# A change to a kernel

A Trainium2 kernel in Tile for eight cores. Each change is traced through the code before it is run; then its result is given, and at the end why.

## The inputs

From the reference program:

~~~python
D_MODEL = 1024
BATCH = 1
SEQ = 256
DEPTH = 2
PLE_DIM = 256
N_HEADS = 16
HEAD_DIM = 64
ATT_DIM = N_HEADS * HEAD_DIM
NSA_KV_HEADS = 4
NSA_KV_DIM = NSA_KV_HEADS * HEAD_DIM
CMP_BLOCK = 32
CMP_STRIDE = 16
CMP_HIDDEN = 256
SEL_BLOCK = 64
SEL_TOPN = 16
WINDOW = 512
NSA_Q_BLOCK = 64
NSA_PROJ = ATT_DIM + 6 * NSA_KV_DIM + 3 * N_HEADS
MOBA_KV_HEADS = 4
MOBA_KV_DIM = MOBA_KV_HEADS * HEAD_DIM
MOBA_BLOCK = 256
MOBA_TOPK = 3
MOBA_Q_BLOCK = 16
N_GROUPS = 4
EXPERTS_PER_GROUP = 8
N_EXPERTS = N_GROUPS * EXPERTS_PER_GROUP
TOPK_IN_GROUP = 2
D_EXPERT = 128
NORM_EPS = 1e-6
FORCED_SCORE = 1e9
kernel_name = 'hybrid_nsa_moba_yoco_hmoe'
~~~

## The kernel

This version passes the check below. Parts that the changes do not touch are left out, as marked.

~~~python
import numpy as np
import ml_dtypes
import concourse.bass as bass
from concourse import mybir
BF = mybir.dt.bfloat16
F32 = mybir.dt.float32
A = mybir.AluOpType
ACT = mybir.ActivationFunctionType
X = mybir.AxisListType.X
GROUPS = [list(range(8))]
CORES = ("core_a", "core_b", "hbm")
NEG = -1e30
# ... lines 13 to 15 left out
def input_shard_spec():
    moe = (None, CORES, None, None)
# ... lines 18 to 28 left out
def consts():
    k = np.arange(128)
    ident = np.eye(128, dtype=np.float32)
# ... lines 32 to 34 left out
    blk = np.zeros((128, 128))
# ... lines 36 to 45 left out
    kaug = np.zeros((33, 2, 256))
    for b in range(2):
        kaug[b, b] = 1
# ... lines 49 to 52 left out
    kaug = np.concatenate([kaug.reshape(33, 512), kc], axis=1).astype(bf)
    qaug = np.zeros((8, 33, 2, 256), dtype=bf)
    for core in range(8):
        for h in range(2):
            r = SLOPES[core * 2 + h]
            for i in range(3):
                p = np.float32(r).astype(bf)
                qaug[core, 2 + i, h] = p
# ... lines 61 to 65 left out
    return c, kaug, qaug.reshape(8 * 33, 512), sel.reshape(8 * 32, 512)
def kernel(tc, ins, outs):
    nc = tc.nc
    with (
        tc.sbuf_pool(name="sb", bufs=1) as sb,
# ... lines 71 to 77 stand in the diff
        self.sb, self.wk, self.psp = sb, wk, psp
    def T(self, name, shape, dt=BF, tag=None):
        return self.sb.tile(shape, dt, name=name, tag=tag or name)
    def W(self, tag, shape, dt=F32, bufs=2):
        return self.wk.tile(shape, dt, tag=tag, name=tag, bufs=bufs)
    def P(self, shape, dt=F32, big=False):
        if big:
            return self.psp.tile(shape, dt, tag="big", name="big", bufs=2)
        return self.psp.tile(shape, dt, tag="mm", name="mm", bufs=4)
    def mm(self, out, l, r, start, stop):
        self.nc.tensor.matmul(out, l, r, start=start, stop=stop, skip_group_check=True)
    def gather(self, out, in_, **pat):
        tc = self.tc
        with tc.collective(replica_groups=GROUPS, shared_outs=[out], sems=1) as cc:
            inc = cc.remote_dma_broadcast_einops(out, in_, remote_sem=cc.sems[0], **pat)
# ... lines 93 to 120 stand in the diff
        pid = self.pid = nc.partition_id()
        c, kaug, qaug, sel = consts()
        q, q3 = nc.sync, nc.gpsimd
# ... lines 124 to 129 stand in the diff
        self.ident, self.ones, self.blk = call[:, 0:128], call[:, 128:256], call[:, 256:384]
        self.mask, self.maskT = call[:, 384:512], call[:, 512:640]
        self.cmT, self.cm = call[:, 640:896], call[:, 896:928]
# ... lines 133 to 176 stand in the diff
            q.dma_start(out=out, in_=wi[:, bass.ds(c0, n)].rearrange("(k p) f -> p k f", p=128))
        self.wq = T("wq", [128, 8, 128])
        self.wkk = T("wkk", [128, 8, 128])
        self.wcc = T("wcc", [128, 8, 128])
# ... lines 181 to 183 left out
        sect(self.wq[:, :, 0:128], pid * 128, 128)
        self.w1 = []
        for n in ("k", "v"):
            w = T("w1" + n, [128, 8, 256])
            q.dma_start(out=w[:], in_=ins[f"a_c{n}_w1"][0].rearrange("(c p) f -> p c f", p=128))
# ... lines 189 to 198 stand in the diff
            q3.dma_start(out=w[:], in_=ins[f"a_c{n}_w2"][0].rearrange("(c p) f -> p c f", p=128))
            self.w2.append(w)
        self.xo = T("xo", [32, 1024])
        q3.dma_start(out=self.xo[:], in_=ins["x"][0, bass.ds(pid * 32, 32)])
# ... lines 203 to 218 stand in the diff
            self.brow.append(b)
# ... lines 220 to 242 stand in the diff
        src = (self.ins["a_w_out"] if i == 0 else self.ins["b_w_out"])[0].rearrange("(k p) f -> p k f", p=128)
        for k in range(lo, hi):
            self.load(self.wo[i][:, k], src[:, k], gate)
    def load_gu(self, i, lo, hi, gate=None):
        if lo == 0:
            self.wg[i] = self.T(f"wg{i}", [128, 4, 8, 128], tag="wg")
            self.wu[i] = self.T(f"wu{i}", [128, 4, 8, 128], tag="wu")
        for e in range(lo, hi):
            for w, n in ((self.wg[i], "moe_w_gate"), (self.wu[i], "moe_w_up")):
                self.load(w[:, e].rearrange("p (a j) f -> p a (j f)", j=2), self.ins[n][i, e].rearrange("(a p j) f -> p a (j f)", a=4, j=2), gate)
    def load_wd(self, i, gate=None):
        self.wd[i] = self.T(f"wd{i}", [128, 4, 1024], tag="wd")
        for e in range(4):
            self.load(self.wd[i][:, e], self.ins["moe_w_down"][i, e], gate)
    def load_wpp(self, i, gate=None):
        self.wpp[i] = self.T(f"wpp{i}", [128, 2, 1024], tag="wpp")
# ... lines 259 to 261 left out
    def load_wpg(self, i, gate=None):
        self.wpg[i] = self.T(f"wpg{i}", [128, 8, 1024], tag="wpg")
# ... lines 264 to 266 left out
    def load_l1(self, gate=None):
        self.wqb = self.T("wqb", [128, 8, 128])
        self.load(self.wqb[:].rearrange("p (a j) f -> p a (j f)", j=2), self.ins["b_w_q"][0].rearrange("(a p j) f -> p a (j f)", a=4, j=2), gate)
        self.wkb = self.T("wkb", [128, 8, 128])
        g = self.pid // 2
        for lo in (0, 64):
# ... lines 273 to 275 left out
    def rsqrt(self, tag, ps, n, shape):
        l = self.W(tag + "l", shape)
        self.act(l[:], ps, ACT.Ln, bias=self.eps[:shape[0]], scale=1.0 / n)
        r = self.W(tag + "r", shape)
        self.act(r[:], l[:], ACT.Exp, scale=-0.5)
        return r
# ... lines 282 to 288 left out
    def resid(self, name, halves, square=True):
        nc = self.nc
        h = self.T(name, [128, 256], F32)
        sq = self.W("nsq", [128, 256], BF)
        for z, ps in enumerate(halves):
# ... lines 294 to 300 left out
    def sumsq(self, sq):
        ps = self.P([128, 32])
# ... lines 303 to 307 left out
    def layer0_in(self):
# ... lines 309 to 313 left out
        self.xnT = self.T("xnT", [128, 8, 256])
        self.act(junk[:], self.xs[:, 0], ACT.Square, accum_out=ss[:, 0:1])
        nc.vector.scalar_tensor_tensor(out=junk2[:], in0=self.xs[:, 1], scalar=1.0, in1=self.xs[:, 1], op0=A.mult, op1=A.mult, accum_out=ss[:, 1:2])
        for t in range(2):
            r = self.rsqrt("xr", ss[:, t:t + 1], 1024.0, [128, 1])
            nc.vector.tensor_scalar(out=xn[:, t], in0=self.xs[:, t], scalar1=r[:], scalar2=None, op0=A.mult)
            for hf in range(2):
                ps = self.P([128, 4, 128], BF)
# ... lines 322 to 324 left out
                if hf == 0:
                    nc.vector.tensor_tensor(
                        out=self.xnT[:, 0:4, t * 128:(t + 1) * 128], in0=ps[:],
                        in1=self.lmixf[:, 0:4].unsqueeze(2).to_broadcast([128, 4, 128]), op=A.mult)
                else:
                    for k in range(4):
                        self.act(self.xnT[:, 4 + k, t * 128:(t + 1) * 128], ps[:, k], ACT.Copy, scale=self.lmixf[:, 4 + k:5 + k])
    def own_x(self):
        nc = self.nc
        ps = self.P([128, 8, 32], BF)
        for a in range(4):
            for j in range(2):
# ... lines 337 to 351 stand in the diff
        for k in range(8):
            self.mm(psc[:], self.wcc[:, k], self.xnT[:, k], k == 0, k == 7)
        pp = self.P([128, 2, 8], BF)
        self.k2 = []
        for i in range(2):
            t2 = self.T(f"k2{i}", [128, 272])
            lo = 64 * i
            nc.tensor.transpose(pp[:, i], self.pos[i][:], self.ident[0:8, 0:8])
            nc.vector.memset(t2[:, 256:272], 0.0)
            nc.vector.tensor_copy(t2[:, 256:272:2], pp[:, i])
# ... lines 362 to 373 stand in the diff
        nc.vector.memset(self.va[:], 1.0)
        self.gate = self.T("gate", [128, 2, 6], F32)
        for t in range(2):
# ... lines 377 to 383 stand in the diff
        self.act(ge[:], gflat, ACT.Exp, scale=-1.0)
        nc.vector.tensor_scalar(out=ge[:], in0=ge[:], scalar1=1.0, scalar2=None, op0=A.add)
        nc.vector.reciprocal(gflat, ge[:])
    def compress_a(self):
        nc = self.nc
        ph = self.P([128, 4, 17])
        for i in range(2):
# ... lines 391 to 407 stand in the diff
        nc.vector.tensor_tensor(out=z[:], in0=two[:, 0, :, 0:15], in1=two[:, 1, :, 1:16], op=A.add)
        nc.vector.tensor_tensor(out=z[:], in0=z[:], in1=pb[:].unsqueeze(2).to_broadcast([128, 4, 15]), op=A.add)
        u = self.T("cu", [128, 4, 15], F32)
        nc.vector.tensor_tensor(out=u[:], in0=z[:], in1=z[:], op=A.mult)
        nc.vector.tensor_scalar(out=u[:], in0=u[:], scalar1=0.044715, scalar2=1.0, op0=A.mult, op1=A.add)
        nc.vector.tensor_tensor(out=u[:], in0=u[:], in1=z[:], op=A.mult)
        nc.vector.tensor_scalar(out=u[:], in0=u[:], scalar1=-50.0, scalar2=None, op0=A.max)
        self.act(u[:], u[:], ACT.Exp, scale=-2.0 * 0.7978845608028654)
        nc.vector.tensor_scalar(out=u[:], in0=u[:], scalar1=1.0, scalar2=None, op0=A.add)
        nc.vector.reciprocal(u[:], u[:])
        hid = self.T("chid", [128, 4, 15])
        nc.vector.tensor_tensor(out=hid[:], in0=u[:], in1=z[:], op=A.mult)
        pk = self.P([64, 15])
        for hb in range(2):
            self.mm(pk[:], self.w2[0][:, hb], hid[:, hb], hb == 0, hb == 1)
        sq = self.T("csq", [64, 15])
        self.act(sq[:], pk[:], ACT.Square)
        p2 = self.P([64, 15])
        self.mm(p2[:], self.blk[0:64, 0:64], sq[:], True, True)
        r = self.rsqrt("cr", p2[:], 64.0, [64, 15])
        nc.vector.scalar_tensor_tensor(out=self.kcTa[0:64, 0:15], in0=pk[:], scalar=self.hgf[0:64, 2:3], in1=r[:], op0=A.mult, op1=A.mult)
        pv = self.P([15, 64])
        for hb in range(2):
            self.mm(pv[:], hid[:, 2 + hb], self.w2[1][:, hb], hb == 0, hb == 1)
        self.vca = self.T("vca", [15, 65])
        nc.vector.memset(self.vca[:], 1.0)
        nc.vector.tensor_copy(self.vca[:, 0:64], pv[:])
    def set_max(self, qTa, m, row, nb, qt):
        nc = self.nc
        pm = self.P([128, 2, 128], BF)
        for h in range(2):
            nc.tensor.transpose(pm[row:row + nb, h], m[:, h, 0:nb], self.ident)
# ... lines 440 to 445 stand in the diff
            s = self.P([128, 2, nb, nk], big=(n * nk > 512))
            for h in range(2):
                for b in range(nb):
                    self.mm(s[:, h, b], qTa[:, h, qt * 128:qt * 128 + 128], kTa[:, b, 0:nk], True, False)
# ... lines 450 to 458 stand in the diff
            n = 2 * nb
            o = self.T(f"pt{tag}{kt}", [128, 2, nb, nq])
            s = self.P([128, 2, nb, nq], big=(n * nq > 512))
            for h in range(2):
                for b in range(nb):
                    self.mm(s[:, h, b], kTa[:, b, kt * 128:kt * 128 + 128], qTa[:, h, kt * 128:256], True, False)
                    self.mm(s[:, h, b, 0:128], self.ident, self.maskT, False, True)
                if n * nq > 512:
                    self.act(o[:, h], s[:, h], ACT.Exp)
            if n * nq <= 512:
# ... lines 469 to 478 stand in the diff
            for h in range(2):
                self.mm(sc[:, qt, h, 0:15], self.qTa[:, h, qt * 128:qt * 128 + 128], self.kcTa[:, 0:15], True, False)
                self.mm(sc[:, qt, h, 0:15], self.ident, self.cm[:, qt * 16:qt * 16 + 15], False, True)
        mc = self.W("mc", [128, 2, 2], F32)
# ... lines 483 to 543 stand in the diff
        halves = []
        for z in range(2):
            ps = self.P([128, 4, 32])
            for q in range(4):
                a, j = 2 * z + q // 2, q % 2
                for r in range(8):
                    self.mm(ps[:, q], self.wo[i][:, r, a * 256 + j:a * 256 + 256:2], oall[:, r], r == 0, r == 7)
            halves.append(ps[:].rearrange("p a b -> p (a b)"))
        self.resid(f"hm{i}", halves)
    def mulr(self, out, a, r):
        return self.nc.vector.tensor_tensor(out=out.rearrange("p (k t) -> p k t", k=8), in0=a.rearrange("p (k t) -> p k t", k=8),
                                     in1=r[:].unsqueeze(1).to_broadcast([128, 8, 32]), op=A.mult)
    def moe_in(self, i):
        nc = self.nc
        h = self.h
# ... lines 559 to 565 stand in the diff
        self.gather(xall[:].rearrange("p r k t -> p r (k t)"), hi[:], repeat="R p f -> S p R f")
        self.xall = xall
        xf = self.W("xff", [128, 256])
        self.mulr(xf[:], hg[:], r)
        lo = self.W("xlo", [128, 256], BF)
        nc.vector.tensor_tensor(out=lo[:], in0=xf[:], in1=hi[:], op=A.subtract)
        pr = self.P([32, 36])
        for k in range(8):
            self.mm(pr[:], hi[:, 32 * k:32 * k + 32], self.wr[i][:, k], k == 0, False)
# ... lines 575 to 607 left out
        call = self.T(f"cwall{i}", [32, 8, 32])
        self.gather(call[:], cwT[:], repeat="R p f -> S p R f")
        self.call = call
    def moe_gu(self, i, e):
        nc = self.nc
        xall = self.xall
        gu = self.P([128, 2, 256])
        for z, w in ((0, self.wg[i]), (1, self.wu[i])):
            for k in range(8):
                self.mm(gu[:, z].rearrange("p (r t) -> p r t", r=8), w[:, e, k], xall[:, :, k], k == 0, k == 7)
        t = self.W("mt", [128, 256])
        self.act(t[:], gu[:, 0], ACT.Tanh, scale=0.5)
        s = self.W("ms", [128, 256])
        nc.vector.scalar_tensor_tensor(out=s[:], in0=t[:], scalar=1.0, in1=gu[:, 0], op0=A.add, op1=A.mult)
        sv = self.T(f"ms2{i}{e}", [128, 256], tag=f"ms2{e}")
        nc.vector.tensor_tensor(out=sv[:], in0=s[:], in1=gu[:, 1], op=A.mult)
        return sv
    def moe_cb(self, i):
        cb = self.T(f"cb{i}", [128, 4, 256], tag="cb")
        for z in range(2):
            pc = self.P([128, 2, 256])
            for e in range(2):
                self.mm(pc[:, e], self.sel[:, 2 * z + e], self.call[:].rearrange("p r t -> p (r t)"), True, True)
            self.act(cb[:, 2 * z:2 * z + 2], pc[:], ACT.Copy)
        self.cb = cb
        self.y2 = [self.P([128, 4, 256], big=True) for _ in range(2)]
    def moe_down(self, i, e, sv):
        hd = self.T(f"hid{i}{e}", [128, 256], tag=f"hid{e}")
        self.nc.vector.tensor_tensor(out=hd[:], in0=sv[:], in1=self.cb[:, e], op=A.mult)
# ... lines 637 to 655 stand in the diff
            for q in range(2):
                o = y[:, :, 4 * z + 2 * q:4 * z + 2 * q + 2].rearrange("p r k t -> p k r t")
                src = self.y2[z][:, 2 * q:2 * q + 2].rearrange("p k (r t) -> p k r t", r=8)
                if q == 0:
                    self.ev_y = nc.vector.tensor_copy(o, src)
                else:
                    self.act(o, src, ACT.Copy)
        self.gather(yall[:], y[:].rearrange("p s k t -> p s (k t)"), rearrange="R p S f -> S p R f")
        self.yall = yall
    def moe_out(self, i):
        halves = []
        for z in range(2):
            ps = self.P([128, 128])
# ... lines 669 to 672 left out
    def ple_pre(self, i):
        nc = self.nc
        pt = self.P([128, 2, 32], BF)
# ... lines 676 to 679 left out
        ps = self.P([128, 8, 32])
        for a in range(4):
            for j in range(2):
                for k in range(2):
                    self.mm(ps[:, 2 * a + j], self.wpp[i][:, k, a * 256 + j:a * 256 + 256:2], pT[:, k], k == 0, k == 1)
        pp = self.T(f"pp{i}", [128, 256], F32)
        nc.vector.tensor_scalar(out=pp[:], in0=ps[:].rearrange("p a b -> p (a b)"), scalar1=0.5, scalar2=None, op0=A.mult)
        return pp
    def ple(self, i, pp):
        nc = self.nc
        h = self.h
# ... lines 691 to 697 stand in the diff
        sq = self.W("nsq", [128, 256], BF)
        for z in range(2):
            sl = slice(128 * z, 128 * z + 128)
            ps = self.P([128, 4, 32])
            for q in range(4):
                a, j = 2 * z + q // 2, q % 2
                for k in range(8):
                    self.mm(ps[:, q], self.wpg[i][:, k, a * 256 + j:a * 256 + 256:2], xp[:, 32 * k:32 * k + 32], k == 0, k == 7)
            t = self.W("pt", [128, 128])
            self.act(t[:], ps[:].rearrange("p a b -> p (a b)"), ACT.Tanh, scale=0.5)
            u = self.W("pu", [128, 128])
            nc.vector.scalar_tensor_tensor(out=u[:], in0=t[:], scalar=1.0, in1=pp[:, sl], op0=A.add, op1=A.mult)
            nc.vector.tensor_tensor(out=h3[:, sl], in0=u[:], in1=h[:, sl], op=A.add)
            if i == 0:
                nc.vector.tensor_tensor(out=sq[:, sl], in0=h3[:, sl], in1=h3[:, sl], op=A.mult)
        self.h = h3
        if i == 0:
            self.load_table("natural_log_exp_and_others")
# ... lines 716 to 721 stand in the diff
    def layer1_proj(self):
        nc = self.nc
        r = self.norm()
        hn = self.T("hn1", [128, 256])
# ... lines 726 to 748 stand in the diff
        for k in range(8):
            nc.tensor.transpose(ps[:, k], self.h[:, 32 * k:32 * k + 32], self.ident)
        nat = self.T("nat", [32, 4, 128, 2], tag="xn")
        for j in range(2):
            src = ps[:].rearrange("t (a j) p -> t a j p", j=2)[:, :, j]
            if j == 0:
                nc.vector.tensor_copy(nat[:, :, :, j], src)
            else:
                self.act(nat[:, :, :, j], src, ACT.Copy)
        fin = self.T("fin", [32, 8, 1024], tag="wo0")
        self.gather(fin[:], nat[:].rearrange("t a p j -> t (a p j)"), repeat="R p f -> S p R f")
# ... lines 760 to 780 stand in the diff
        self.load_wpp(0, self.ev_cw)
        self.load_wpg(0)
        self.moe(0)
# ... lines 784 to 795 stand in the diff
        self.moe_in(1)
        self.load_gu(1, 2, 4, self.ev_hi)
        self.load_wd(1)
        self.load_wpp(1, self.ev_cw)
        self.load_wpg(1)
        self.moe(1)
        pp1 = self.ple_pre(1)
        self.moe_out(1)
        self.ple(1, pp1)
        self.final()
~~~

## The check

Each version is built for the chip and then run in the instruction-level simulator with its race detector on. The run must end, and the outputs must be finite and agree with the reference within bounds. A version can fail by a data race, a semaphore race, a deadlock, NaN or inf, wrong values, a read of memory that it has not written, or a refusal by the build. The simulator fills memory that was never written with NaN and refuses most reads of bytes that still belong to an earlier tile. Tile gives a tile its slot at its first write; tiles of one tag take their slots in the order in which the code first writes them, while other ready work may be reordered; a deadlock over slots is found when the kernel is built.

## Change 1, to the kernel above

~~~diff
--- before.py
+++ after.py
@@ -71,7 +71,8 @@
         tc.sbuf_pool(name="wk", bufs=3) as wk,
         tc.psum_pool(name="ps", bufs=1) as psp,
     ):
-        Body(tc, nc, ins, outs, sb, wk, psp).run()
+        with tc.manual_schedule():
+            Body(tc, nc, ins, outs, sb, wk, psp).run()
 class Body:
     def __init__(self, tc, nc, ins, outs, sb, wk, psp):
         self.tc, self.nc, self.ins, self.outs = tc, nc, ins, outs
@@ -93,28 +94,19 @@
             cc.wait_inc(cc.sems[0], inc, acquire=[out])
     def act(self, out, in_, func, **kw):
         i = self.nc.scalar.activation(out, in_, func, **kw)
-        if func in (ACT.Ln, ACT.Tanh):
-            self.after(i, self.table, False)
-            self.users.append(i)
-        self.last_act = i
         return i
-    def after(self, a, b, sync=True):
+    def after(self, a, b):
         if a is None or b is None:
             return
-        c = mybir.DependencyClass.Sync if sync else mybir.DependencyClass.NoSync
-        self.tc.add_manual_dep(a.ins, b.ins.name, mybir.DependencyInfo(c, mybir.DependencyReason.DATA), reason="order")
-    def load_table(self, name, after=()):
-        t = self.nc.scalar.preload_act_table_set(name)
-        for u in list(self.users) + list(after):
-            self.after(t, u, False)
-        self.table, self.users = t, []
+        self.tc.add_manual_dep(a.ins, b.ins.name, mybir.DependencyInfo(mybir.DependencyClass.Sync, mybir.DependencyReason.DATA), reason="order")
+    def load_table(self, name):
+        self.nc.scalar.preload_act_table_set(name)
     def load(self, out, in_, gate=None):
         d = self.nc.sync.dma_start(out=out, in_=in_)
         self.after(d, gate)
         return d
     def setup(self):
         nc, ins, T = self.nc, self.ins, self.T
-        self.table, self.users, self.last_act = None, [], None
         self.load_table("natural_log_exp_and_others")
         warm = T("warm", [128, 512])
         nc.vector.memset(warm[:], 0.0)
@@ -124,6 +116,8 @@
         self.xs = T("xs", [128, 2, 1024])
         for t in range(2):
             q.dma_start(out=self.xs[:, t], in_=ins["x"][0, t * 128:(t + 1) * 128])
+        gl = self.gl = T("gl", [8, 128])
+        q.dma_start(out=gl[:], in_=ins["ln_mix"][0].rearrange("(k p) -> k p", p=128))
         cd = nc.inline_tensor(c, name="c_all")
         call = T("call", [128, c.shape[1]])
         q.dma_start(out=call[:, 0:384], in_=cd[:, 0:384])
@@ -133,44 +127,31 @@
         pw = self.P([128, 512])
         for _ in range(24):
             self.mm(pw[:], warm[:, 0:128], warm[:], True, True)
-        def slow(out, in_, eng=q3):
-            return eng.dma_start(out=out, in_=in_, allow_slow_non_contiguous=True)
-        gr = T("gr", [45, 256])
-        nc.vector.memset(gr[:], 1.0)
         row = lambda ap: ap.rearrange("(o d) -> o d", o=1)
-        q3.dma_start(out=gr[37:45, 0:128], in_=ins["ln_mix"][0].rearrange("(k p) -> k p", p=128))
-        q3.dma_start(out=gr[0:8], in_=ins["ln_mix"].rearrange("l (a f) -> (l a) f", a=4))
-        for i in range(2):
-            q3.dma_start(out=gr[32:33, 64 * i:64 * i + 64], in_=row(ins["a_q_norm"][0]))
-        q3.dma_start(out=gr[33:34, 0:128], in_=ins["a_k_norm"][:, 1:3].rearrange("o l d -> o (l d)"))
+        self.qTa = T("qTa", [97, 2, 256])
+        qd = nc.inline_tensor(qaug, name="c_qaug")
+        q3.dma_start(out=self.qTa[64:97].rearrange("p a b -> p (a b)"), in_=qd[bass.ds(pid * 33, 33), :])
+        kTc = T("kTc", [97, 528])
+        kd = nc.inline_tensor(kaug, name="c_kaug")
+        q3.dma_start(out=kTc[64:97], in_=kd[:, :])
+        self.kTa = kTc[:, 0:512].rearrange("p (a b) -> p a b", a=2)
+        self.kcTa = kTc[:, 512:528]
+        gh = self.gh = T("gh", [6, 128])
+        q3.dma_start(out=gh[0:1, 0:64], in_=row(ins["a_q_norm"][0]))
+        q3.dma_start(out=gh[1:4, 0:64], in_=ins["a_k_norm"][0])
+        q3.dma_start(out=gh[4:5, 0:64], in_=row(ins["b_q_norm"][0]))
+        q3.dma_start(out=gh[5:6, 0:64], in_=row(ins["k_norm_shared"]))
         self.pos = []
         for n in ("k", "v"):
             p = T("pos" + n, [8, 128])
             q3.dma_start(out=p[:], in_=ins[f"a_c{n}_pos"][0].rearrange("(c l) d -> c (l d)", l=2))
             self.pos.append(p)
-        q3.dma_start(out=gr[34:35, 0:64], in_=row(ins["a_k_norm"][0, 0]))
-        q3.dma_start(out=gr[35:36, 0:64], in_=row(ins["b_q_norm"][0]))
-        q3.dma_start(out=gr[35:36, 64:128], in_=row(ins["b_q_norm"][0]))
-        q3.dma_start(out=gr[36:37, 0:64], in_=row(ins["k_norm_shared"]))
-        q3.dma_start(out=gr[8:16], in_=ins["ln_ffn"].rearrange("l (a f) -> (l a) f", a=4))
-        q3.dma_start(out=gr[16:24], in_=ins["ln_ple"].rearrange("l (a f) -> (l a) f", a=4))
-        q3.dma_start(out=gr[24:28], in_=ins["kv_norm"].rearrange("(a f) -> a f", a=4))
         self.eps = T("eps", [128, 1], F32)
         nc.vector.memset(self.eps[:], EPS)
         self.onesf = T("onesf", [1, 32])
         nc.vector.memset(self.onesf[:], 1.0)
-        self.qTa = T("qTa", [97, 2, 256])
-        qd = nc.inline_tensor(qaug, name="c_qaug")
-        q3.dma_start(out=self.qTa[64:97].rearrange("p a b -> p (a b)"), in_=qd[bass.ds(pid * 33, 33), :])
-        self.kTa = T("kTa", [97, 2, 256])
-        self.kcTa = T("kcTa", [97, 16])
-        kd = nc.inline_tensor(kaug, name="c_kaug")
-        q3.dma_start(out=self.kTa[64:97].rearrange("p a b -> p (a b)"), in_=kd[:, 0:512])
-        q3.dma_start(out=self.kcTa[64:97], in_=kd[:, 512:528])
         self.qTb = T("qTb", [97, 2, 256])
         self.kTb = T("kTb", [97, 1, 256])
-        nc.gpsimd.tensor_copy(self.qTb[64:97], self.qTa[64:97])
-        nc.gpsimd.tensor_copy(self.kTb[64:97], self.kTa[64:97, 0:1])
         wi = ins["a_w_in"][0]
         g = pid // 2
         def sect(out, c0, n):
@@ -189,10 +170,10 @@
             self.w1.append(w)
         sect(self.wkk[:, :, 0:64], 1024 + 512 + g * 64, 64)
         sect(self.wkk[:, :, 64:128], 1024 + 1024 + g * 64, 64)
+        q.dma_start(out=call[:, 384:928], in_=cd[:, 384:928])
         sect(self.wv[:, :, 0:64], 1024 + 768 + g * 64, 64)
         sect(self.wv[:, :, 64:128], 1024 + 1280 + g * 64, 64)
         sect(self.wv[:, :, 128:134], 2560 + pid * 6, 6)
-        q.dma_start(out=call[:, 384:928], in_=cd[:, 384:928])
         self.w2 = []
         for n in ("k", "v"):
             w = T("w2" + n, [128, 2, 64])
@@ -203,16 +184,23 @@
         sd = nc.inline_tensor(sel, name="c_sel")
         self.sel = T("sel", [32, 4, 128])
         q3.dma_start(out=self.sel[:].rearrange("p a b -> p (a b)"), in_=sd[bass.ds(pid * 32, 32), :])
-        self.wr, self.brow, self.po = [], [], []
+        self.gr = T("gr", [28, 256])
+        q3.dma_start(out=self.gr[8:16], in_=ins["ln_ffn"].rearrange("l (a f) -> (l a) f", a=4))
+        q3.dma_start(out=self.gr[16:24], in_=ins["ln_ple"].rearrange("l (a f) -> (l a) f", a=4))
+        q3.dma_start(out=self.gr[24:28], in_=ins["kv_norm"].rearrange("(a f) -> a f", a=4))
+        q3.dma_start(out=self.gr[0:8], in_=ins["ln_mix"].rearrange("l (a f) -> (l a) f", a=4))
+        self.wr, self.brow, self.po, self.wre = [], [], [], []
+        self.wo, self.wg, self.wu, self.wd, self.wpg, self.wpp = {}, {}, {}, {}, {}, {}
+    def small_loads(self):
+        nc, ins, T, q3 = self.nc, self.ins, self.T, self.nc.gpsimd
+        def slow(out, in_):
+            return q3.dma_start(out=out, in_=in_, allow_slow_non_contiguous=True)
         for i in range(2):
             wge = T(f"wge{i}", [128, 8, 4])
             wee = T(f"wee{i}", [128, 8, 32])
             slow(wge[:].rearrange("p (a j) f -> p a (j f)", j=2), ins["moe_w_group"][i].rearrange("(a p j) f -> p a (j f)", a=4, j=2))
             slow(wee[:].rearrange("p (a j) f -> p a (j f)", j=2), ins["moe_w_expert"][i].rearrange("(a p j) f -> p a (j f)", a=4, j=2))
-            w = T(f"wr{i}", [128, 8, 36])
-            nc.gpsimd.tensor_copy(w[:, :, 0:4], wge[:])
-            nc.gpsimd.tensor_copy(w[:, :, 4:36], wee[:])
-            self.wr.append(w)
+            self.wre.append((wge, wee))
             b = T(f"br{i}", [1, 36])
             q3.dma_start(out=b[:, 0:4], in_=ins["moe_b_group"][i:i + 1])
             q3.dma_start(out=b[:, 4:36], in_=ins["moe_b_expert"][i:i + 1])
@@ -220,23 +208,41 @@
             p = T(f"po{i}", [32, 256])
             q3.dma_start(out=p[:], in_=ins["p"][i, 0])
             self.po.append(p)
-        self.wo, self.wg, self.wu, self.wd, self.wpg, self.wpp = {}, {}, {}, {}, {}, {}
-        self.gr = gr
-    def gains(self):
+    def router_w(self):
+        for i in range(2):
+            w = self.T(f"wr{i}", [128, 8, 36])
+            self.nc.gpsimd.tensor_copy(w[:, :, 0:4], self.wre[i][0][:])
+            self.nc.gpsimd.tensor_copy(w[:, :, 4:36], self.wre[i][1][:])
+            self.wr.append(w)
+    def gain_mix(self):
+        nc = self.nc
+        pg = self.P([128, 8], BF)
+        nc.tensor.transpose(pg[:], self.gl[:], self.ident[0:8, 0:8])
+        self.lmixf = self.T("lmixf", [128, 8], F32)
+        nc.vector.tensor_copy(self.lmixf[:], pg[:])
+    def gain_heads(self):
+        nc = self.nc
+        nc.vector.tensor_copy(self.gh[:, 64:128], self.gh[:, 0:64])
+        ph = self.P([128, 6], BF)
+        nc.tensor.transpose(ph[:], self.gh[:], self.ident[0:6, 0:6])
+        f = self.hgf = self.T("hgf", [128, 6], F32)
+        nc.vector.tensor_copy(f[0:64, 1:2], ph[0:64, 2:3])
+        nc.vector.tensor_copy(f[64:128, 1:2], ph[64:128, 3:4])
+        nc.vector.tensor_copy(f[:, 2:3], ph[:, 1:2])
+        nc.vector.tensor_copy(f[:, 4:5], ph[:, 5:6])
+        nc.vector.tensor_scalar(out=f[:, 0:1], in0=ph[:, 0:1], scalar1=0.125, scalar2=None, op0=A.mult)
+        nc.vector.tensor_scalar(out=f[:, 3:4], in0=ph[:, 4:5], scalar1=0.125, scalar2=None, op0=A.mult)
+    def gain_rows(self):
         nc = self.nc
         pg = self.P([128, 2, 28], BF)
         for j in range(2):
             nc.tensor.transpose(pg[:, j], self.gr[0:28, j:256:2], self.ident[0:28, 0:28])
-        self.gf = self.T("gf", [128, 28, 2], F32)
-        nc.vector.tensor_copy(self.gf[:], pg[:].rearrange("p j v -> p v j"))
-        self.gf = self.gf[:].rearrange("p v j -> p (v j)")
-        ph = self.P([128, 45], BF)
-        nc.tensor.transpose(ph[:], self.gr[:, 0:128], self.ident[0:45, 0:45])
-        self.hgf = self.T("hgf", [128, 13], F32)
-        nc.vector.tensor_copy(self.hgf[:], ph[:, 32:45])
-        self.lmixf = self.hgf[:, 5:13]
-        for i in (0, 3):
-            nc.vector.tensor_scalar(out=self.hgf[:, i:i + 1], in0=self.hgf[:, i:i + 1], scalar1=0.125, scalar2=None, op0=A.mult)
+        gf = self.T("gf", [128, 28, 2], F32)
+        nc.vector.tensor_copy(gf[:], pg[:].rearrange("p j v -> p v j"))
+        self.gf = gf[:].rearrange("p v j -> p (v j)")
+    def copy_aug(self):
+        self.nc.gpsimd.tensor_copy(self.qTb[64:97], self.qTa[64:97])
+        self.nc.gpsimd.tensor_copy(self.kTb[64:97], self.kTa[64:97, 0:1])
     def load_wo(self, i, lo, hi, gate=None):
         if lo == 0:
             self.wo[i] = self.T(f"wo{i}", [128, 8, 1024])
@@ -337,15 +343,22 @@
                 nc.tensor.transpose(ps[:, 2 * a + j], self.xo[:, a * 256 + j:a * 256 + 256:2], self.ident[0:32, 0:32])
         self.h = self.T("h0", [128, 256], F32)
         nc.vector.tensor_copy(self.h[:], ps[:].rearrange("p a b -> p (a b)"))
-    def qk_norm(self, ps, nparts, outs):
-        nc = self.nc
+    def proj(self, w, x):
+        ps = self.P([128, 256])
+        for k in range(8):
+            o, r = (ps[:].rearrange("p (r t) -> p r t", r=8), x[:, :, k]) if len(x.shape) == 4 else (ps[:], x[:, k])
+            self.mm(o, w[:, k], r, k == 0, k == 7)
+        return ps
+    def qk_sq(self, ps, n):
         sq = self.W("hsq", [128, 256], BF)
-        self.act(sq[:nparts], ps[:nparts], ACT.Square)
+        self.act(sq[:n], ps[:n], ACT.Square)
         p2 = self.P([128, 256])
-        self.mm(p2[:nparts], self.blk[:nparts, :nparts], sq[:nparts], True, True)
-        r = self.rsqrt("hr", p2[:nparts], 64.0, [nparts, 256])
+        self.mm(p2[:n], self.blk[:n, :n], sq[:n], True, True)
+        return p2
+    def qk_out(self, ps, p2, n, outs):
+        r = self.rsqrt("hr", p2[:n], 64.0, [n, 256])
         for lo, gcol, out in outs:
-            nc.vector.scalar_tensor_tensor(out=out, in0=ps[lo:lo + 64], scalar=self.hgf[lo:lo + 64, gcol:gcol + 1], in1=r[lo:lo + 64], op0=A.mult, op1=A.mult)
+            self.nc.vector.scalar_tensor_tensor(out=out, in0=ps[lo:lo + 64], scalar=self.hgf[lo:lo + 64, gcol:gcol + 1], in1=r[lo:lo + 64], op0=A.mult, op1=A.mult)
     def proj_c(self):
         nc = self.nc
         psc = self.P([128, 256])
@@ -362,12 +375,6 @@
             nc.vector.tensor_copy(t2[0:64, 0:256], psc[lo:lo + 64])
             self.act(t2[64:128, 0:255], psc[lo:lo + 64, 1:256], ACT.Copy)
             self.k2.append(t2)
-    def proj_qk(self):
-        for w, gc, dst in ((self.wq, 0, self.qTa), (self.wkk, 1, self.kTa)):
-            ps = self.P([128, 256])
-            for k in range(8):
-                self.mm(ps[:], w[:, k], self.xnT[:, k], k == 0, k == 7)
-            self.qk_norm(ps, 128, [(0, gc, dst[0:64, 0]), (64, gc, dst[0:64, 1])])
     def proj_v(self):
         nc = self.nc
         self.va = self.T("va", [128, 2, 2, 65])
@@ -377,7 +384,7 @@
             psv = self.P([128, 134])
             for k in range(8):
                 self.mm(psv[:], self.xnT[:, k, t * 128:t * 128 + 128], self.wv[:, k], k == 0, k == 7)
-            self.act(self.va[:, t, :, 0:64], psv[:, 0:128].rearrange("p (b d) -> p b d", b=2), ACT.Copy)
+            nc.vector.tensor_copy(self.va[:, t, :, 0:64], psv[:, 0:128].rearrange("p (b d) -> p b d", b=2))
             nc.vector.tensor_scalar(out=self.gate[:, t], in0=psv[:, 128:134], scalar1=-80.0, scalar2=None, op0=A.max)
         ge = self.T("ge", [128, 12], F32)
         gflat = self.gate[:].rearrange("p a b -> p (a b)")
@@ -391,17 +398,20 @@
             for hb in range(2):
                 for c in range(8):
                     self.mm(ph[:, 2 * i + hb], self.w1[i][:, c, hb * 128:hb * 128 + 128], self.k2[i][:, 2 * c:2 * c + 257:16], c == 0, c == 7)
-        hx = self.T("hx", [128, 68], F32)
+        hx = self.hx = self.T("hx", [128, 68], F32)
         self.ev_hx = nc.vector.tensor_copy(hx[:], ph[:].rearrange("p a b -> p (a b)"))
+    def compress_ag(self):
+        hx = self.hx
         hall = self.T("hall", [128, 8, 68], F32)
         self.gather(hall[:], hx[:], repeat="R p f -> S p R f")
         self.hall = hall
+    def compress_two(self):
+        g2 = (self.pid // 2) * 2
+        self.two = self.T("two", [128, 2, 4, 17], F32)
+        self.nc.gpsimd.tensor_copy(self.two[:].rearrange("p r a b -> p r (a b)"), self.hall[:, bass.ds(g2, 2), :])
     def compress_b(self):
         nc = self.nc
-        pid, hall = self.pid, self.hall
-        g2 = (pid // 2) * 2
-        two = self.T("two", [128, 2, 4, 17], F32)
-        nc.gpsimd.tensor_copy(two[:].rearrange("p r a b -> p r (a b)"), hall[:, bass.ds(g2, 2), :])
+        two = self.two
         pb = self.T("pb", [128, 4], F32)
         nc.vector.tensor_tensor(out=pb[:], in0=two[:, 0, :, 16], in1=two[:, 1, :, 16], op=A.add)
         z = self.T("cz", [128, 4, 15], F32)
@@ -440,6 +450,7 @@
         nc.vector.tensor_copy(qTa[row:row + nb, :, qt * 128:qt * 128 + 128], pm[row:row + nb])
     def scores(self, qTa, kTa, nb):
         nc = self.nc
+        ms = []
         for qt in range(2):
             nk = 128 * (qt + 1)
             n = 2 * nb
@@ -450,9 +461,10 @@
                     self.mm(s[:, h, b, qt * 128:nk], self.ident, self.mask, False, True)
             m = self.W("m", [128, 2, nb], BF)
             nc.vector.tensor_reduce(out=m[:], in_=s[:], axis=X, op=A.max, negate=True)
-            self.set_max(qTa, m, 64, nb, qt)
+            ms.append(m)
+        for qt in range(2):
+            self.set_max(qTa, ms[qt], 64, nb, qt)
     def probs(self, qTa, kTa, nb, tag):
-        nc = self.nc
         pt = []
         for kt in range(2):
             nq = 256 - 128 * kt
@@ -469,10 +481,30 @@
                 self.act(o[:], s[:], ACT.Exp)
             pt.append(o)
         return pt
+    def pv(self, pt, va, nb, qt):
+        po = self.P([128, 2, nb, 65])
+        for h in range(2):
+            for b in range(nb):
+                if qt == 0:
+                    self.mm(po[:, h, b], pt[0][:, h, b, 0:128], va[:, 0, b], True, True)
+                else:
+                    self.mm(po[:, h, b], pt[0][:, h, b, 128:256], va[:, 0, b], True, False)
+                    self.mm(po[:, h, b], pt[1][:, h, b], va[:, 1, b], False, True)
+        return po
+    def attn0_pv(self, pt):
+        self.po_sw = [self.pv(pt, self.va, 2, qt) for qt in range(2)]
     def attn0_sw(self):
-        self.scores(self.qTa, self.kTa, 2)
-        return self.probs(self.qTa, self.kTa, 2, "a")
-    def attn0(self, pt):
+        nc = self.nc
+        ts = self.ts = self.T("tsum", [128, 2, 2, 64], F32)
+        for qt in range(2):
+            po = self.po_sw[qt]
+            co = self.W("cosw", [128, 2, 2])
+            nc.vector.reciprocal(co[:], po[:, :, :, 64])
+            nc.vector.tensor_tensor(out=co[:], in0=co[:], in1=self.gate[:, qt].rearrange("p (h b) -> p h b", h=2)[:, :, 1:3], op=A.mult)
+            t4 = self.W("t4", [128, 2, 2, 64])
+            nc.vector.tensor_tensor(out=t4[:], in0=po[:, :, :, 0:64], in1=co[:].unsqueeze(3).to_broadcast([128, 2, 2, 64]), op=A.mult)
+            nc.vector.tensor_tensor(out=ts[:, qt], in0=t4[:, :, 0], in1=t4[:, :, 1], op=A.add)
+    def attn0_cmp(self):
         nc = self.nc
         sc = self.P([128, 2, 2, 16])
         for qt in range(2):
@@ -483,61 +515,49 @@
         nc.vector.tensor_reduce(out=mc[:], in_=sc[:, :, :, 0:15], axis=X, op=A.max)
         mcb = self.W("mcb", [128, 2, 2, 1], BF)
         nc.vector.tensor_scalar(out=mcb[:, :, :, 0], in0=mc[:], scalar1=-1e20, scalar2=-1.0, op0=A.max, op1=A.mult)
+        pm = self.P([128, 2, 2, 128], BF)
         for qt in range(2):
-            self.set_max(self.qTa, mcb[:, qt], 96, 1, qt)
+            for h in range(2):
+                nc.tensor.transpose(pm[96:97, h, qt], mcb[:, qt, h], self.ident)
+        nc.vector.tensor_copy(self.qTa[96:97].rearrange("p h f -> p (h f)"), pm[96:97].rearrange("p h q f -> p (h q f)"))
         ptc = self.T("ptc", [15, 2, 256])
         s = self.P([15, 2, 256])
         for h in range(2):
             self.mm(s[:, h], self.kcTa[:, 0:15], self.qTa[:, h], True, False)
             self.mm(s[:, h], self.ident[:, 0:15], self.cmT, False, True)
         self.act(ptc[:], s[:], ACT.Exp)
-        oT = self.T("oT0", [128, 256])
+        po = self.P([128, 2, 2, 65])
         for qt in range(2):
-            po = self.P([128, 2, 3, 65])
             for h in range(2):
-                for b in range(2):
-                    if qt == 0:
-                        self.mm(po[:, h, 1 + b], pt[0][:, h, b, 0:128], self.va[:, 0, b], True, True)
-                    else:
-                        self.mm(po[:, h, 1 + b], pt[0][:, h, b, 128:256], self.va[:, 0, b], True, False)
-                        self.mm(po[:, h, 1 + b], pt[1][:, h, b], self.va[:, 1, b], False, True)
-                self.mm(po[:, h, 0], ptc[:, h, qt * 128:qt * 128 + 128], self.vca[:], True, True)
-            co = self.W("co", [128, 2, 3])
-            nc.vector.tensor_scalar(out=co[:], in0=po[:, :, :, 64], scalar1=1e-30, scalar2=None, op0=A.max)
-            nc.vector.reciprocal(co[:], co[:])
-            nc.vector.tensor_tensor(out=co[:], in0=co[:], in1=self.gate[:, qt].rearrange("p (h b) -> p h b", h=2), op=A.mult)
-            o = self.W("o", [128, 2, 64], BF)
-            for h in range(2):
-                t = self.W("ot", [128, 64])
-                nc.vector.tensor_scalar(out=t[:], in0=po[:, h, 1, 0:64], scalar1=co[:, h, 1:2], scalar2=None, op0=A.mult)
-                nc.vector.scalar_tensor_tensor(out=t[:], in0=po[:, h, 2, 0:64], scalar=co[:, h, 2:3], in1=t[:], op0=A.mult, op1=A.add)
-                nc.vector.scalar_tensor_tensor(out=o[:, h], in0=po[:, h, 0, 0:64], scalar=co[:, h, 0:1], in1=t[:], op0=A.mult, op1=A.add)
-            pt_ = self.P([128, 128], BF)
-            nc.tensor.transpose(pt_[:], o[:].rearrange("p a b -> p (a b)"), self.ident)
-            self.ev_o = self.act(oT[:, qt * 128:qt * 128 + 128], pt_[:], ACT.Copy)
+                self.mm(po[:, qt, h], ptc[:, h, qt * 128:qt * 128 + 128], self.vca[:], True, True)
+        co = self.W("co", [128, 2, 2])
+        nc.vector.tensor_scalar(out=co[:], in0=po[:, :, :, 64], scalar1=1e-30, scalar2=None, op0=A.max)
+        nc.vector.reciprocal(co[:], co[:])
+        nc.vector.tensor_tensor(out=co[:], in0=co[:], in1=self.gate[:].rearrange("p q (h b) -> p q h b", h=2)[:, :, :, 0], op=A.mult)
+        t4 = self.W("t4", [128, 2, 2, 64])
+        nc.vector.tensor_tensor(out=t4[:], in0=po[:, :, :, 0:64], in1=co[:].unsqueeze(3).to_broadcast([128, 2, 2, 64]), op=A.mult)
+        o = self.W("o", [128, 2, 128], BF)
+        nc.vector.tensor_tensor(out=o[:].rearrange("p q (h d) -> p q h d", h=2), in0=t4[:], in1=self.ts[:], op=A.add)
+        return self.o_T(o, 0)
+    def o_T(self, o, i):
+        oT = self.T(f"oT{i}", [128, 256])
+        pt_ = self.P([128, 2, 128], BF)
+        for qt in range(2):
+            self.nc.tensor.transpose(pt_[:, qt], o[:, qt], self.ident)
+        self.ev_o = self.act(oT[:], pt_[:].rearrange("p a b -> p (a b)"), ACT.Copy)
         return oT
     def attn1(self):
         nc = self.nc
         self.scores(self.qTb, self.kTb, 1)
+        self.layer1_v()
         pt = self.probs(self.qTb, self.kTb, 1, "b")
-        oT = self.T("oT1", [128, 256])
+        o = self.W("o", [128, 2, 128], BF)
         for qt in range(2):
-            po = self.P([128, 2, 65])
-            for h in range(2):
-                if qt == 0:
-                    self.mm(po[:, h], pt[0][:, h, 0, 0:128], self.vb[:, 0], True, True)
-                else:
-                    self.mm(po[:, h], pt[0][:, h, 0, 128:256], self.vb[:, 0], True, False)
-                    self.mm(po[:, h], pt[1][:, h, 0], self.vb[:, 1], False, True)
+            po = self.pv(pt, self.vb, 1, qt)[:, :, 0]
             co = self.W("co1", [128, 2])
             nc.vector.reciprocal(co[:], po[:, :, 64])
-            o = self.W("o", [128, 2, 64], BF)
-            for h in range(2):
-                nc.vector.tensor_scalar(out=o[:, h], in0=po[:, h, 0:64], scalar1=co[:, h:h + 1], scalar2=None, op0=A.mult)
-            pt_ = self.P([128, 128], BF)
-            nc.tensor.transpose(pt_[:], o[:].rearrange("p a b -> p (a b)"), self.ident)
-            self.ev_o = self.act(oT[:, qt * 128:qt * 128 + 128], pt_[:], ACT.Copy)
-        return oT
+            nc.vector.tensor_tensor(out=o[:, qt].rearrange("p (h d) -> p h d", h=2), in0=po[:, :, 0:64], in1=co[:].unsqueeze(2).to_broadcast([128, 2, 64]), op=A.mult)
+        return self.o_T(o, 1)
     def attn_out(self, i, oT):
         oall = self.T(f"oall{i}", [128, 8, 32])
         self.gather(oall[:], oT[:].rearrange("p (s f) -> p s f", s=8), rearrange="R p S f -> S p R f")
@@ -559,7 +579,7 @@
         hg = self.W("hgain", [128, 256])
         nc.vector.tensor_tensor(out=hg[:], in0=h[:], in1=self.gffn[i], op=A.mult)
         r = self.norm()
-        self.load_table("exp_and_others", [self.last_act])
+        self.load_table("exp_and_others")
         hi = self.T(f"hi{i}", [128, 256])
         self.ev_hi = self.mulr(hi[:], hg[:], r)
         xall = self.T(f"xf{i}", [128, 8, 8, 32], tag="xf")
@@ -637,19 +657,16 @@
         for k in range(8):
             a, j = k // 2, k % 2
             self.mm(self.y2[k // 4][:, k % 4], self.wd[i][:, e, a * 256 + j:a * 256 + 256:2], hd[:], e == 0 and j == 0, e == 3)
-    def moe(self, i, mid=None):
-        nc = self.nc
-        sv = {0: self.moe_gu(i, 0), 1: self.moe_gu(i, 1)}
+    def moe(self, i):
+        nc = self.nc
+        sv = [self.moe_gu(i, e) for e in range(3)]
         self.moe_cb(i)
-        self.moe_down(i, 0, sv[0])
-        sv[2] = self.moe_gu(i, 2)
-        self.moe_down(i, 1, sv[1])
-        sv[3] = self.moe_gu(i, 3)
+        for e in range(2):
+            self.moe_down(i, e, sv[e])
+        sv.append(self.moe_gu(i, 3))
         self.load_table("natural_log_exp_and_others")
-        self.moe_down(i, 2, sv[2])
-        if mid:
-            mid()
-        self.moe_down(i, 3, sv[3])
+        for e in range(2, 4):
+            self.moe_down(i, e, sv[e])
         y = self.T(f"y{i}", [128, 8, 8, 32], tag="y")
         yall = self.T(f"yall{i}", [128, 8, 256], tag="yall")
         for z in range(2):
@@ -691,7 +708,7 @@
         hg = self.W("hgain", [128, 256])
         nc.vector.tensor_tensor(out=hg[:], in0=h[:], in1=self.gple[i], op=A.mult)
         r = self.norm()
-        self.load_table("exp_and_others", [self.last_act])
+        self.load_table("exp_and_others")
         xp = self.W("xp", [128, 256], BF)
         self.mulr(xp[:], hg[:], r)
         h3 = self.T(f"hp{i}", [128, 256], F32 if i == 0 else BF)
@@ -716,6 +733,8 @@
             self.sumsq(sq)
     def layer1_pre(self):
         nc = self.nc
+        self.vb = self.T("vb", [128, 2, 1, 65])
+        nc.vector.memset(self.vb[:], 1.0)
         for w, g0 in ((self.wqb, 8), (self.wkb, 48)):
             n = w.shape[2]
             nc.vector.tensor_tensor(out=w[:], in0=w[:], in1=self.gf[:, g0:g0 + 8].unsqueeze(2).to_broadcast([128, 8, n]), op=A.mult)
@@ -726,23 +745,22 @@
         self.ev_hn = self.mulr(hn[:], self.h[:], r)
         xall = self.T("xm1", [128, 8, 8, 32], tag="xf")
         self.gather(xall[:].rearrange("p r k t -> p r (k t)"), hn[:], repeat="R p f -> S p R f")
-        psq = self.P([128, 256])
-        v3 = lambda p: p.rearrange("p (r t) -> p r t", r=8)
-        for k in range(8):
-            self.mm(v3(psq[:]), self.wqb[:, k], xall[:, :, k], k == 0, k == 7)
-        self.qk_norm(psq, 128, [(0, 3, self.qTb[0:64, 0]), (64, 3, self.qTb[0:64, 1])])
-        psk = self.P([128, 256])
-        for k in range(8):
-            self.mm(v3(psk[:]), self.wkb[:, k], xall[:, :, k], k == 0, k == 7)
-        self.qk_norm(psk, 64, [(0, 4, self.kTb[0:64, 0])])
-        self.vb = self.T("vb", [128, 2, 65])
-        nc.vector.memset(self.vb[:], 1.0)
-        vT = self.T("vT", [128, 256])
-        self.act(vT[64:128], psk[64:128], ACT.Copy)
+        self.load_wo(1, 2, 8, self.ev_hn)
+        self.load_gu(1, 0, 1)
+        psq = self.proj(self.wqb, xall)
+        psk = self.proj(self.wkb, xall)
+        q2 = self.qk_sq(psq, 128)
+        k2 = self.qk_sq(psk, 64)
+        self.qk_out(psq, q2, 128, [(0, 3, self.qTb[0:64, 0]), (64, 3, self.qTb[0:64, 1])])
+        self.qk_out(psk, k2, 64, [(0, 4, self.kTb[0:64, 0])])
+        self.vT = self.T("vT", [128, 256])
+        self.act(self.vT[64:128], psk[64:128], ACT.Copy)
+    def layer1_v(self):
+        nc = self.nc
         pv = self.P([128, 2, 64], BF)
         for t in range(2):
-            nc.tensor.transpose(pv[:, t], vT[64:128, t * 128:t * 128 + 128], self.ident[64:128, 64:128])
-        nc.vector.tensor_copy(self.vb[:, :, 0:64], pv[:])
+            nc.tensor.transpose(pv[:, t], self.vT[64:128, t * 128:t * 128 + 128], self.ident[64:128, 64:128])
+        nc.vector.tensor_copy(self.vb[:, :, 0, 0:64], pv[:])
     def final(self):
         nc = self.nc
         ps = self.P([32, 8, 128], BF)
@@ -760,21 +778,36 @@
         nc.sync.dma_start(out=self.outs[0][0].rearrange("(r t) d -> t r d", r=8), in_=fin[:])
     def run(self):
         self.setup()
-        self.gains()
+        self.gain_mix()
         self.layer0_in()
         self.proj_c()
+        psq = self.proj(self.wq, self.xnT)
+        q2 = self.qk_sq(psq, 128)
+        self.gain_heads()
+        self.qk_out(psq, q2, 128, [(0, 0, self.qTa[0:64, 0]), (64, 0, self.qTa[0:64, 1])])
+        self.compress_a()
         self.load_wo(0, 0, 2)
-        self.proj_qk()
-        self.compress_a()
+        self.small_loads()
+        self.copy_aug()
+        self.compress_ag()
+        psk = self.proj(self.wkk, self.xnT)
+        k2 = self.qk_sq(psk, 128)
+        self.qk_out(psk, k2, 128, [(0, 1, self.kTa[0:64, 0]), (64, 1, self.kTa[0:64, 1])])
         self.load_wo(0, 2, 8, self.ev_hx)
         self.load_gu(0, 0, 2)
+        self.scores(self.qTa, self.kTa, 2)
         self.proj_v()
+        pt = self.probs(self.qTa, self.kTa, 2, "a")
+        self.compress_two()
+        self.router_w()
+        self.attn0_pv(pt)
+        self.compress_b()
+        self.attn0_sw()
+        oT = self.attn0_cmp()
         self.own_x()
-        pt = self.attn0_sw()
-        self.compress_b()
-        oT = self.attn0(pt)
+        self.gain_rows()
+        self.load_gu(0, 2, 4, self.ev_o)
         self.prep_norm()
-        self.load_gu(0, 2, 4, self.ev_o)
         self.attn_out(0, oT)
         self.moe_in(0)
         self.load_wd(0, self.ev_hi)
@@ -784,12 +817,10 @@
         pp0 = self.ple_pre(0)
         self.load_l1(self.ev_y)
         self.load_wo(1, 0, 2)
+        self.layer1_pre()
         self.moe_out(0)
-        self.layer1_pre()
         self.ple(0, pp0)
         self.layer1_proj()
-        self.load_wo(1, 2, 8, self.ev_hn)
-        self.load_gu(1, 0, 1)
         oT = self.attn1()
         self.load_gu(1, 1, 2, self.ev_o)
         self.attn_out(1, oT)
~~~

### Trace

1. Hunks, in order.
 - `run()` is wrapped in `tc.manual_schedule()`.
 - `act`, `after` and `load_table` lose their NoSync table edges.
 - `setup`: new `gl` [8,128] and `gh` [6,128]; `kTc` [97,528] replaces `kTa` and `kcTa`; `gr` shrinks to [28,256]; small loads move out.
 - `small_loads`, `router_w`, `gain_mix`, `gain_heads`, `gain_rows` and `copy_aug` are split off.
 - `qk_norm` becomes `proj`, `qk_sq` and `qk_out`; the `va` copy moves to VectorE.
 - Compress is cut into `compress_a`, `compress_ag`, `compress_two` and `compress_b`.
 - `scores` delays `set_max`; `pv`, `attn0_pv`, `attn0_sw`, `attn0_cmp` and `o_T` replace `attn0`; `attn1` is rebuilt.
 - `moe` is reordered, `layer1_v` split off, `vb` becomes [128,2,1,65], and `run` is reordered.

2. Activation tables. Does Ln or Tanh meet the wrong set now that `self.after(t, u, False)` is gone? The Trainium skill says a function missing from the active set gives wrong results without a fault, but that a pass normally puts a load before every activation that needs one, so a wrong order would rather cost extra table loads. In code order: setup loads natural_log; layer 0 norms use Ln and Exp; `moe_in` does `r = self.norm()` and then loads exp_and_others; Tanh runs for e = 0, 1, 2, then e = 3 in `sv.append(self.moe_gu(i, 3))`, and only then natural_log is loaded. `ple` runs Ln inside `norm`, loads exp, uses Tanh twice, and at i = 0 reloads natural_log ahead of layer 1's Ln. In written order every user has its set. This leans on `manual_schedule` keeping ACT in written order, which its name says and no printed line contradicts.

3. Head gains. `gh` rows: 0 q norm, 1 to 3 `a_k_norm[0]`, 4 b_q, 5 shared k. All of columns 0:64 are loaded, and `nc.vector.tensor_copy(self.gh[:, 64:128], self.gh[:, 0:64])` fills the rest before the transpose, so nothing unwritten is read. After it, `ph` column 2 goes to f[0:64,1] and column 3 to f[64:128,1]: k-norm rows 1 and 2, what `gr[33]` held. Column 1 goes to f 2, column 5 to f 4, and columns 0 and 4 times 0.125 to f 0 and f 3. Column 5 of `hgf` stays unwritten; the `gcol` values used are 0, 1, 3, 4, plus `2:3` in `compress_b`. The transpose writes 6 bf16 per partition, an even run, so every pair fills a word.

4. `gl` and `gr`. `gl` row k is elements 128k onward, as `gr[37:45]` was. It moves from gpsimd to sync. A cast would need gpsimd; `x` and `a_w_in` already go by sync into BF tiles. The dtype of `ln_mix` is not printed, so a small doubt stays. `gr` rows 0:8, 8:16, 16:24 and 24:28 are all loaded at width 256, so dropping its memset exposes nothing. `self.gf` is set in `gain_rows`, before `prep_norm` and `layer1_pre`.

5. Augmented rows. `kTc[64:97]` takes all 528 columns, and `consts` builds 512 + 16. `copy_aug` must see `qTa[64:97]` before the maxima overwrite rows 64, 65 and 96. In `run` it stands before `scores`; earlier only `qTa[0:64]` is written. Later writers wait by Tile's WAR tracking.

6. PSUM slots. "mm" has 4 and "big" 2 of two banks each: 4 + 4 = 8 banks. In written order, can a fifth tile be needed while four await a later reader?
 - Layer 0 q: psq, q2 and `ph` make 3, freed by `qk_out`.
 - Scores, nb = 2: qt 0 gives 4·128 = 512, mm; qt 1 gives 1024, big; then pm. No excess.
 - Layer 1: psq, psk, q2 and k2 make exactly 4; the `sumsq` tile was consumed by `norm()`. The next P is in `scores`, after both `qk_out` calls and the vT copy.
 - `po_sw` holds 2 from `attn0_pv` to `attn0_sw`, and `compress_b` lies between. There pk and p2 make 4, and then `pv = self.P([15, 64])` asks for one more.

7. That last place needs care. pk and p2 are last read by `scalar_tensor_tensor(out=self.kcTa[0:64, 0:15], in0=pk[:] ...)` and by the Ln in `rsqrt`, both written before pv's first matmul. Two slots therefore come free without `attn0_sw`. Strict rotation would instead pick po_sw[0]'s slot, whose reader follows `tensor_copy(self.vca[:, 0:64], pv[:])` on VectorE, and that would be a cycle. The allocator takes from a free pool and a slot is given at first write, so pv gets pk's or p2's slot. This closes on the free pool, and it is the narrowest point.

8. `attn0_cmp` PSUM: sc, pm (1024 B), s (2 × 256 × 4 = 2048 B, one bank) and po; sc is done at the reduce and pm at its copy. Fits.

9. Accumulation bits in `pv`. For qt = 1 each (h, b) pair runs start then finish before the next pair starts, so a `first_mm` clear never falls inside an open group. In `moe_down`, `e == 0 and j == 0` starts k = 0, 2, 4, 6, each the first column of a 2 KiB bank; e still runs 0, 1, 2, 3. Holds.

10. Attention arithmetic. `gate[:, qt]` is (h b), and `[:, :, 1:3]` pairs with b = 0, 1, formerly po columns 1 and 2. `ts[:, qt]` sums over b into [128,2,64]. Can the reciprocal without the 1e-30 floor hit zero? Each row includes its diagonal, and the bf16 maximum keeps that row's largest exponent near 0, so its sum is positive. The compressed branch, which may be empty, keeps `scalar1=1e-30`. `co` is [128,q,h], matching `gate[...][:, :, :, 0]`. `o` is (q, h d), and `o_T` places qt in column blocks of 128, as before. Each VectorE op has at most one PSUM tensor input, and its SBUF tensors start at partition 0.

11. Compressed maximum. `mcb[:, qt, h]` is [128,1] and goes to `pm[96:97, h, qt]`, 128 wide. The copy flattens (h q f) into `qTa[96:97]` (h f) with f = 128·q + t. Correct.

12. Layer 1. `len(x.shape) == 4` picks the r, t form for `xall`, while `xnT` has three dims. `vb` is set to ones in `layer1_pre`, `layer1_v` fills `vb[:, :, 0, 0:64]`, and `pv(...)[:, :, 0]` gives [128,2,65]. Column 64 stays 1. `vT[64:128]` is written in `layer1_proj`, before `layer1_v`.

13. Queues. Sync gates: ev_hx, ev_o, ev_hi, ev_cw, ev_y and ev_hn each belong to an instruction written before the gated load. Does `load_gu(1, 0, 1)` wait on wg0? Its readers are in `moe(0)`, earlier. `layer1_pre` on VectorE waits for `load_l1`, gated by ev_y, also earlier. On gpsimd, `compress_two` follows the gather and `router_w` follows `small_loads`. No backward edge.

14. Work tags. "m" has 2 buffers with two held in `ms`; "t4", "hsq" and "o" are never held beyond 2. SBUF grows by a few KiB. Do left-out lines use `self.last_act` or a third argument of `after`? They are not shown.

15. Weighing. No printed line yields a certain fault. The riskiest new access is pv's first write in `compress_b` while `po_sw` holds two slots; the kcTa line and the Ln in `rsqrt` free pk and p2 ahead of it. Residual doubts are the allocator's choice there, the `ln_mix` dtype, and the ordering by `manual_schedule`. The forecast is a pass, with deadlock the likeliest alternative.

Verdict before the run: it passes the check (chance of passing: 75 in 100).

### Result

The version passed the check.

## Why change 1 passed

A near version produced NaN or inf:

~~~text
concourse.bass_interp.WorkerFailure: Worker process crashed during simulation: 1 (exit code 1), 2 (exit code 1)
Worker 1 raised bass_rust.NonfiniteError: dt.float32@mm_1195_set:[[512, 128], [1, 512]]_acted has 182 nonfinite elements, 0.2777099609375%
(The other workers' errors are in this exception's `raised`, and on stderr.)
~~~

From that version to this one:

~~~diff
--- before.py
+++ after.py
@@ -788,6 +788,7 @@
         self.compress_a()
         self.load_wo(0, 0, 2)
+        self.small_loads()
+        self.copy_aug()
         self.compress_ag()
-        self.small_loads()
         psk = self.proj(self.wkk, self.xnT)
         k2 = self.qk_sq(psk, 128)
@@ -799,5 +800,4 @@
         pt = self.probs(self.qTa, self.kTa, 2, "a")
         self.compress_two()
-        self.copy_aug()
         self.router_w()
         self.attn0_pv(pt)
~~~

The delicate place is where `copy_aug` stands. `scores` runs the score matmuls first and only then lets `set_max` write the negated row maxima into rows 64 and 65 of `qTa`. `copy_aug` copies `qTa[64:97]` into `qTb`. Here it is called before `self.scores(self.qTa, self.kTa, 2)`, so `qTb` gets the constants.

In the near version `self.copy_aug()` follows `probs` and `compress_two`. `small_loads` moves too, but only `compress_ag` lies between its two places and that reads only `hx`, so its move changes no value. Tile orders the copy after the writes before it, so no race appears: `qTb` row 64 takes layer 0's -m0. `kTb` has a 1 in that row (`kaug[b, b] = 1`). Layer 1's `scores` then reduces s - m0, and `set_max` stores m0 - max(s). `probs` takes Exp of s - max(s) + m0, which overflows float32 once m0 is large. Position terms in left-out rows probably make it so.

The message reports 182 nonfinite elements on a [128, 512] `mm` tile marked `_acted`. 182 of 65536 is 0.2777 %, and layer 1's kt = 0 score tile has 2·256 = 512 columns, so that Exp is the likely site; layer 0's kt = 1 tile has the same size but does not use the copy, and `moe_cb`'s `pc` tiles also have it but pass only through `ACT.Copy`, in layer 1 after that Exp. The deciding rule comes from the code: copy the constants before they are overwritten.

On a chip. No chip run of this version is shown, and a pass in the simulator leaves that open.

The trace in hindsight. The forecast was right. Step 5 decided it: "`copy_aug` must see `qTa[64:97]` before the maxima overwrite rows 64, 65 and 96", closed by its place ahead of `scores`. The weighing ranked the slot for `pv` riskiest; the near run points to the copy.

Step 10 is false in "its SBUF tensors start at partition 0": `attn0_cmp` copies into `self.qTa[96:97]`, partition 96, and `set_max` into row 64. Nothing depended on it.

Step 2 rested on a guess about `manual_schedule`, step 7 on the free pool, and step 13 partly on left-out lines, where `ev_cw` is set. The pass settles, for the build and simulator, the slot for `pv`, the `ln_mix` load on sync, and the left-out uses of removed names.

To carry over. When a copy of a buffer's constant rows is moved, check that it still precedes, in written order, the first instruction that overwrites those rows; dependency tracking keeps a late copy ordered, but with the wrong data.
